# A change to a kernel

A Trainium2 kernel in Tile. Each change is traced through the code before it is run; then its result is given, and at the end why.

## The inputs

From the reference program:

~~~python
D_MODEL = 2048
BATCH = 1
SEQ = 512
DEPTH = 1
ML_HEADS = 8
ML_QK_DIM = D_MODEL // 2 // ML_HEADS
ML_V_DIM = D_MODEL // ML_HEADS
ML_QK_WIDTH = ML_HEADS * ML_QK_DIM
ML_WIDTH = ML_HEADS * ML_V_DIM
GATE_SOFTCAP = 15.0
DN_HEADS = 16
DN_HEAD_DIM = D_MODEL // DN_HEADS
DN_WIDTH = DN_HEADS * DN_HEAD_DIM
CONV_WIDTH = 4
CHUNK = 64
NORM_EPS = 1e-6
IN_SIZES = (ML_QK_WIDTH, ML_QK_WIDTH, ML_WIDTH, ML_WIDTH, ML_WIDTH, ML_HEADS, ML_HEADS,
            3 * DN_WIDTH, DN_WIDTH, DN_HEADS, DN_HEADS,
            D_MODEL, D_MODEL)
IN_DIM = sum(IN_SIZES)
OUT_DIM = ML_WIDTH + DN_WIDTH
kernel_name = "hybrid_mlstm_gdn_gated_merge"
_drawn_inputs = setup_inputs
def setup_inputs(seed: int = 0) -> dict:
    key = jax.random.key(seed)
    ks = jax.random.split(key, 13)
    x = jax.random.normal(ks[0], (BATCH, SEQ, D_MODEL), jnp.float32)
    norm_w = 1.0 + 0.05 * jax.random.normal(ks[1], (DEPTH, D_MODEL), jnp.float32)
    w_in = jax.random.normal(ks[2], (DEPTH, D_MODEL, IN_DIM), jnp.float32) * D_MODEL ** -0.5
    ml_i_bias = 0.1 * jax.random.normal(ks[3], (DEPTH, ML_HEADS), jnp.float32)
    ml_f_bias = 3.0 + 0.5 * jax.random.normal(ks[4], (DEPTH, ML_HEADS), jnp.float32)
    ml_norm_w = 1.0 + 0.05 * jax.random.normal(ks[5], (DEPTH, ML_WIDTH), jnp.float32)
    dn_conv_w = jax.random.normal(ks[6], (DEPTH, CONV_WIDTH, 3 * DN_WIDTH), jnp.float32) * CONV_WIDTH ** -0.5
    dn_a_log = jnp.log(jax.random.uniform(ks[7], (DEPTH, DN_HEADS), jnp.float32, 1.0, 16.0))
    dt = jnp.exp(jax.random.uniform(ks[8], (DEPTH, DN_HEADS), jnp.float32,
                                    math.log(1e-3), math.log(1e-1)))
    dn_dt_bias = dt + jnp.log(-jnp.expm1(-dt))
    dn_norm_w = 1.0 + 0.05 * jax.random.normal(ks[9], (DEPTH, DN_HEAD_DIM), jnp.float32)
    w_out = jax.random.normal(ks[10], (DEPTH, OUT_DIM, D_MODEL), jnp.float32) * OUT_DIM ** -0.5
    final_norm_w = 1.0 + 0.05 * jax.random.normal(ks[11], (D_MODEL,), jnp.float32)
    return {"x": x, "norm_w": norm_w, "w_in": w_in, "ml_i_bias": ml_i_bias,
            "ml_f_bias": ml_f_bias, "ml_norm_w": ml_norm_w, "dn_conv_w": dn_conv_w,
            "dn_a_log": dn_a_log, "dn_dt_bias": dn_dt_bias, "dn_norm_w": dn_norm_w,
            "w_out": w_out, "final_norm_w": final_norm_w}
def setup_inputs(seed=0):
    import zlib
    import numpy as np
    out = dict(_drawn_inputs(seed))
    spreads = {}
    factors = {'ml_i_bias': 64.0, 'ml_norm_w': 8.0, 'dn_norm_w': 4.613}
    for name, (base, spread) in spreads.items():
        noise = np.random.default_rng([zlib.crc32(name.encode()), seed]).standard_normal(out[name].shape)
        drawn = base * np.exp(spread * noise) if base else spread * noise
        out[name] = __import__('jax').numpy.asarray(drawn.astype(out[name].dtype))
    for name, factor in factors.items():
        out[name] = (out[name] * factor).astype(out[name].dtype)
    return out
~~~

## The kernel

This version passes the check below.

~~~python
import math
from contextlib import ExitStack
import concourse.bass as bass
import concourse.tile as tile
from concourse import mybir
from concourse.masks import make_identity
from concourse._compat import with_exitstack
F32 = mybir.dt.float32
F32R = mybir.dt.float32r
AF = mybir.ActivationFunctionType
ALU = mybir.AluOpType
PSUM = mybir.MemoryType.PSUM if hasattr(mybir, "MemoryType") else bass.MemoryType.PSUM
DRAM = bass.MemoryType.DRAM
P = 128
S = 512
NC = S // P
D = 2048
KT = D // P
NB = 256
KP = 2
EPS = 1e-6
CAP = 15.0
MLH, DNH = 8, 16
ML_Q, ML_K, ML_V, ML_O, ML_Z = 0, 1024, 2048, 4096, 6144
ML_I = 8192
DN_Q, DN_K, DN_V, DN_Z = 8208, 10256, 12304, 14352
DN_B = 16400
GATE = 16432
BS = 32
NSYS = 32
UNITS = [("d", 0), ("d", 1), ("m", 0), ("d", 2), ("d", 3), ("m", 1),
         ("d", 4), ("d", 5), ("m", 2), ("d", 6), ("d", 7), ("m", 3)]
@with_exitstack
def hybrid_block(
    ctx: ExitStack,
    tc: tile.TileContext,
    x: bass.AP,
    norm_w: bass.AP,
    w_in: bass.AP,
    ml_i_bias: bass.AP,
    ml_f_bias: bass.AP,
    ml_norm_w: bass.AP,
    dn_conv_w: bass.AP,
    dn_a_log: bass.AP,
    dn_dt_bias: bass.AP,
    dn_norm_w: bass.AP,
    w_out: bass.AP,
    final_norm_w: bass.AP,
    out: bass.AP,
):
    nc = tc.nc
    ctx.enter_context(tc.manual_schedule(engines={mybir.EngineType.PE}))
    V, A, G, T = nc.vector, nc.scalar, nc.gpsimd, nc.tensor
    cp = ctx.enter_context(tc.tile_pool(name="cp", bufs=1))
    wp = ctx.enter_context(tc.tile_pool(name="wp", bufs=4))
    dr = ctx.enter_context(tc.tile_pool(name="dr", bufs=1, space=DRAM))
    rows_d = dr.tile([32, S], F32, tag="rows", name="rows_d")
    h_d = dr.tile([2 * KT, P, S], F32, tag="hd", name="h_d")
    tg_d = dr.tile([NC, P, 2 * D], F32, tag="tgd", name="tg_d")
    ident = cp.tile([P, P], F32, tag="ident", name="ident")
    make_identity(nc, ident)
    ones2 = cp.tile([P, 2], F32, tag="ones2", name="ones2")
    G.memset(ones2, 1.0)
    convc = cp.tile([P, 192], F32, tag="convc", name="convc")
    normc = cp.tile([P, 33], F32, tag="normc", name="normc")
    bia = cp.tile([P, 48], F32, tag="bia", name="bia")
    def load_params(tp, psp):
        nr = tp.tile([33, P], F32, tag="prow", name="nrow")
        nc.scalar.dma_start(nr[0:16, :], norm_w.rearrange("(a p) -> a p", p=P))
        nc.scalar.dma_start(nr[16:32, :], ml_norm_w.rearrange("(a p) -> a p", p=P))
        nc.scalar.dma_start(nr[32:33, :], dn_norm_w.rearrange("(a p) -> a p", p=P))
        cv = dn_conv_w.rearrange("j (a p) -> (j a) p", p=P)
        crs = []
        for i in range(2):
            cr = tp.tile([96, P], F32, tag="crow", name=f"crow{i}", bufs=2)
            nc.scalar.dma_start(cr, cv[i * 96:(i + 1) * 96, :])
            crs.append(cr)
        o = 0
        for ap, n in ((ml_i_bias, MLH), (ml_f_bias, MLH), (dn_a_log, DNH), (dn_dt_bias, DNH)):
            nc.scalar.dma_start(bia[:, o:o + n], ap.partition_broadcast(P))
            o += n
        pt = psp.tile([P, 512], F32, tag="wk", name="pprm")
        T.transpose(pt[:, 0:33], nr, ident[0:33, 0:33])
        for i in range(2):
            T.transpose(pt[:, 64 + 96 * i:160 + 96 * i], crs[i], ident[0:96, 0:96])
        V.tensor_copy(normc[:, 0:16], pt[:, 0:16])
        V.tensor_scalar(out=normc[:, 16:32], in0=pt[:, 16:32], scalar1=0.25, scalar2=None, op0=ALU.mult)
        V.tensor_scalar(out=normc[:, 32:33], in0=pt[:, 32:33], scalar1=0.5, scalar2=None, op0=ALU.mult)
        V.tensor_scalar(out=convc, in0=pt[:, 64:256], scalar1=0.5, scalar2=None, op0=ALU.mult)
    def split_hi(hi, src):
        A.copy(hi, src)
    def split_lo(lo, src, hi):
        V.tensor_tensor(out=lo, in0=src, in1=hi.bitcast(F32), op=ALU.subtract)
    def load_w(ap, nk, ncol):
        with tc.high_priority(offset=4000):
            raw = wp.tile([P, nk, ncol], F32, tag="wr", name="wr")
            hi = wp.tile([P, nk, ncol], F32R, tag="wh", name="wh")
            lo = wp.tile([P, nk, ncol], F32R, tag="wl", name="wl")
            nc.sync.dma_start(raw, ap.rearrange("(k p) n -> p k n", p=P))
            split_hi(hi, raw)
            split_lo(lo, raw, hi)
        return hi, lo
    def win_piece(kt0, col0):
        return load_w(w_in[kt0 * P:(kt0 + KP) * P, col0:col0 + NB], KP, NB)
    clock = {"t": 0}
    active = []
    def start(gen, wait=0):
        active.append([gen, clock["t"] + wait])
    def tick():
        clock["t"] += 1
        for r in list(active):
            if r[1] <= clock["t"]:
                try:
                    r[1] = clock["t"] + (next(r[0]) or 2)
                except StopIteration:
                    active.remove(r)
    ups = ExitStack()
    up = ups.enter_context(tc.tile_pool(name="up", bufs=1, side="right"))
    uh = up.tile([P, KT, S], F32R, tag="uh", name="uh")
    ul = up.tile([P, KT, S], F32R, tag="ul", name="ul")
    pss = ctx.enter_context(ExitStack())
    psj = pss.enter_context(tc.tile_pool(name="psj", bufs=3, space=PSUM))
    psw = pss.enter_context(tc.tile_pool(name="psw", bufs=3, space=PSUM))
    pso = pss.enter_context(tc.tile_pool(name="pso", bufs=2, space=PSUM))
    def proj_cm(col0, before=None):
        ps = [psj.tile([P, S], F32, tag="pj", name="pj") for _ in range(2)]
        for kt0 in range(0, KT, KP):
            hi, lo = win_piece(kt0, col0)
            if before is not None:
                before(kt0)
            for j in range(2):
                for k in range(KP):
                    kt = kt0 + k
                    wsl = slice(j * P, (j + 1) * P)
                    T.matmul(ps[j], hi[:, k, wsl], uh[:, kt, :], start=(kt == 0), stop=False)
                    T.matmul(ps[j], hi[:, k, wsl], ul[:, kt, :], start=False, stop=False)
                    T.matmul(ps[j], lo[:, k, wsl], uh[:, kt, :], start=False, stop=(kt == KT - 1))
                tick()
        return ps
    def proj_tm(col0):
        ps = [psj.tile([P, 2, NB], F32, tag="pj", name="pjt") for _ in range(2)]
        for kt0 in range(0, KT, KP):
            hi, lo = win_piece(kt0, col0)
            for c in range(NC):
                for k in range(KP):
                    kt = kt0 + k
                    o = ps[c // 2][:, c % 2, :]
                    tsl = slice(c * P, (c + 1) * P)
                    T.matmul(o, uh[:, kt, tsl], hi[:, k, :], start=(kt == 0 and c % 2 == 0), stop=False,
                             skip_group_check=True)
                    T.matmul(o, uh[:, kt, tsl], lo[:, k, :], start=False, stop=False, skip_group_check=True)
                    T.matmul(o, ul[:, kt, tsl], hi[:, k, :], start=False, stop=(kt == KT - 1),
                             skip_group_check=True)
                if c % 2:
                    tick()
        return ps
    p0s = ExitStack()
    p0 = p0s.enter_context(tc.tile_pool(name="p0", bufs=1))
    xts = []
    for c in range(NC):
        xt = p0.tile([P, D], F32, tag=f"x{c}", name=f"xt{c}")
        nc.sync.dma_start(xt, x[c * P:(c + 1) * P, :])
        xts.append(xt)
    load_params(p0, psw)
    ss = p0.tile([P, NC], F32, tag="ss", name="ss")
    rs = p0.tile([P, NC], F32, tag="rs", name="rs")
    mhalf = cp.tile([P, NC], F32, tag="mhalf", name="mhalf")
    G.memset(mhalf, -0.5)
    half = cp.tile([P, 2, NC], F32, tag="half", name="half")
    G.memset(half, 0.5)
    for c in range(NC):
        jk = p0.tile([P, D], F32, tag="jk", name="jk", bufs=1)
        A.activation(jk, xts[c], AF.Square, accum_out=ss[:, c:c + 1])
        V.tensor_scalar(out=rs[:, c:c + 1], in0=ss[:, c:c + 1], scalar1=1.0 / D, scalar2=EPS,
                        op0=ALU.mult, op1=ALU.add)
        G.tensor_tensor(out=rs[:, c:c + 1], in0=rs[:, c:c + 1], in1=mhalf[:, c:c + 1], op=ALU.pow)
        V.tensor_scalar(out=xts[c], in0=xts[c], scalar1=rs[:, c:c + 1], scalar2=None, op0=ALU.mult)
    def make_u(kt):
        pool, tg = ((psw, "wk"), (pso, "o"))[kt % 2]
        pt = pool.tile([P, S], F32, tag=tg, name="put")
        for c in range(NC):
            T.transpose(pt[:, c * P:(c + 1) * P], xts[c][:, kt * P:(kt + 1) * P], ident)
        A.activation(uh[:, kt, :], pt, AF.Copy, scale=normc[:, kt:kt + 1])
        V.scalar_tensor_tensor(out=ul[:, kt, :], in0=pt, scalar=normc[:, kt:kt + 1],
                               in1=uh[:, kt, :].bitcast(F32), op0=ALU.mult, op1=ALU.subtract)
    for kt in range(KT):
        make_u(kt)
    p0s.close()
    wks = ExitStack()
    wk = wks.enter_context(tc.tile_pool(name="wkp", bufs=2))
    acol = cp.tile([P, NC, MLH], F32, tag="acol", name="acol")
    emcol = cp.tile([P, NC, MLH], F32, tag="emcol", name="emcol")
    ngam = cp.tile([P, NC, DNH], F32, tag="ngam", name="ngam")
    negeg = cp.tile([P, NC, DNH], F32, tag="negeg", name="negeg")
    beta = cp.tile([P, NC, DNH], F32, tag="beta", name="beta")
    def gates():
        wg = wk.tile([P, KT, 48], F32, tag="aq", name="wg", bufs=4)
        wgh = wk.tile([P, KT, 48], F32R, tag="aq", name="wgh", bufs=4)
        wgl = wk.tile([P, KT, 48], F32R, tag="aq", name="wgl", bufs=4)
        nc.scalar.dma_start(wg[:, :, 0:16], w_in[:, ML_I:ML_I + 16].rearrange("(k p) n -> p k n", p=P))
        nc.scalar.dma_start(wg[:, :, 16:48], w_in[:, DN_B:DN_B + 32].rearrange("(k p) n -> p k n", p=P))
        split_hi(wgh, wg)
        split_lo(wgl, wg, wgh)
        yield 1
        pgt = psw.tile([P, NC, 48], F32, tag="wk", name="pgt")
        for c in range(NC):
            tsl = slice(c * P, (c + 1) * P)
            for kt in range(KT):
                T.matmul(pgt[:, c, :], uh[:, kt, tsl], wgh[:, kt, :], start=(kt == 0), stop=False)
                T.matmul(pgt[:, c, :], uh[:, kt, tsl], wgl[:, kt, :], start=False, stop=False)
                T.matmul(pgt[:, c, :], ul[:, kt, tsl], wgh[:, kt, :], start=False, stop=(kt == KT - 1))
        sml = wk.tile([P, 10, NC, 24], F32, tag="big", name="sml", bufs=3)
        gt = wk.tile([P, NC, 48], F32, tag="big", name="gt", bufs=3)
        V.tensor_copy(gt, pgt)
        tb = sml[:, 0, :, 0:16]
        A.activation(tb, gt[:, :, 16:32], AF.Tanh, scale=0.5)
        V.tensor_scalar(out=beta, in0=tb, scalar1=0.5, scalar2=0.5, op0=ALU.mult, op1=ALU.add)
        cf = sml[:, 1, :, 0:16]
        V.tensor_tensor(out=cf, in0=gt[:, :, 0:16], in1=bia[:, 0:16].unsqueeze(1).to_broadcast([P, NC, 16]), op=ALU.add)
        A.activation(cf, cf, AF.Tanh, scale=1.0 / CAP)
        y, e, z, z2, sr, sp = (sml[:, i] for i in range(2, 8))
        V.tensor_scalar(out=y[:, :, 0:8], in0=cf[:, :, 8:16], scalar1=-CAP, scalar2=None, op0=ALU.mult)
        V.tensor_tensor(out=y[:, :, 8:24], in0=gt[:, :, 32:48], in1=bia[:, 32:48].unsqueeze(1).to_broadcast([P, NC, 16]), op=ALU.add)
        V.tensor_scalar(out=cf[:, :, 0:8], in0=cf[:, :, 0:8], scalar1=CAP, scalar2=None, op0=ALU.mult)
        V.scalar_tensor_tensor(out=e, in0=y, scalar=-1.0, in1=y, op0=ALU.mult, op1=ALU.max)
        A.activation(e, e, AF.Exp, scale=-1.0)
        V.tensor_scalar(out=z, in0=e, scalar1=2.0, scalar2=None, op0=ALU.add)
        V.reciprocal(z, z)
        V.tensor_tensor(out=z, in0=z, in1=e, op=ALU.mult)
        V.tensor_tensor(out=z2, in0=z, in1=z, op=ALU.mult)
        V.tensor_scalar(out=sr, in0=z2, scalar1=2.0 / 17.0, scalar2=2.0 / 15.0, op0=ALU.mult, op1=ALU.add)
        for n in (13, 11, 9, 7, 5, 3, 1):
            V.tensor_tensor(out=sr, in0=sr, in1=z2, op=ALU.mult)
            V.tensor_scalar(out=sr, in0=sr, scalar1=2.0 / n, scalar2=None, op0=ALU.add)
        V.tensor_tensor(out=sr, in0=sr, in1=z, op=ALU.mult)
        V.scalar_tensor_tensor(out=sp, in0=y, scalar=0.0, in1=sr, op0=ALU.max, op1=ALU.add)
        V.tensor_scalar(out=sp[:, :, 0:8], in0=sp[:, :, 0:8], scalar1=-1.0, scalar2=None, op0=ALU.mult)
        ea = sml[:, 8, 0, 0:16]
        A.activation(ea, bia[:, 16:32], AF.Exp)
        V.scalar_tensor_tensor(out=sp[:, :, 8:24], in0=sp[:, :, 8:24], scalar=-1.0,
                               in1=ea.unsqueeze(1).to_broadcast([P, NC, 16]), op0=ALU.mult, op1=ALU.mult)
        yield 10
        pri = psw.tile([P, S], F32, tag="wk", name="pri")
        prf = psw.tile([P, S], F32, tag="wk", name="prf")
        prg = pso.tile([P, S], F32, tag="o", name="prg")
        for c in range(NC):
            tsl = slice(c * P, (c + 1) * P)
            T.transpose(pri[0:MLH, tsl], cf[:, c, 0:8], ident)
            T.transpose(prf[0:MLH, tsl], sp[:, c, 0:8], ident)
            T.transpose(prg[0:DNH, tsl], sp[:, c, 8:24], ident)
        def row(n, name, tag="g"):
            return wk.tile([n, S], F32, tag=tag, name=name, bufs=2 if tag in ("ke", "dm") else 4)
        ir, fr, gr = row(MLH, "ir"), row(MLH, "fr"), row(DNH, "gr", "dm")
        A.copy(ir, pri[0:MLH, :])
        V.tensor_copy(fr, prf[0:MLH, :])
        V.tensor_copy(gr, prg[0:DNH, :])
        msk = row(DNH, "msk", "ke")
        G.memset(msk, 1.0)
        G.memset(msk.rearrange("p (c t) -> p c t", t=P)[:, :, 0:1], 0.0)
        br, mr, gam = row(MLH, "br"), row(MLH, "mr"), row(DNH, "gam", "dm")
        V.tensor_tensor_scan(out=gam, data0=msk, data1=gr, initial=0.0, op0=ALU.mult, op1=ALU.add)
        nc.scalar.dma_start(rows_d[16:32, :], gam)
        V.tensor_tensor_scan(out=br, data0=msk[0:MLH, :], data1=fr, initial=0.0, op0=ALU.mult, op1=ALU.add)
        V.tensor_tensor_scan(out=mr, data0=fr, data1=ir, initial=0.0, op0=ALU.add, op1=ALU.max)
        nr, iw, ar, er = row(MLH, "nr", "ke"), row(MLH, "iw", "vn"), row(MLH, "ar", "vn"), row(MLH, "er", "vn")
        V.tensor_tensor(out=nr, in0=br, in1=mr, op=ALU.subtract)
        V.tensor_tensor(out=ar, in0=ir, in1=br, op=ALU.subtract)
        A.activation(er, mr, AF.Exp, scale=-1.0)
        A.activation(iw[:, 0:P], nr[:, 0:P], AF.Exp)
        for c in range(1, NC):
            A.activation(iw[:, c * P:(c + 1) * P], nr[:, c * P:(c + 1) * P], AF.Exp, bias=mr[:, c * P - 1:c * P])
        nc.scalar.dma_start(rows_d[0:8, :], nr)
        nc.scalar.dma_start(rows_d[8:16, :], iw)
        yield 6
        pc = psw.tile([P, NC, 32], F32, tag="wk", name="pc")
        for c in range(NC):
            tsl = slice(c * P, (c + 1) * P)
            T.transpose(pc[:, c, 16:32], gam[:, tsl], ident[0:DNH, 0:DNH])
            T.transpose(pc[:, c, 0:8], ar[:, tsl], ident[0:MLH, 0:MLH])
            T.transpose(pc[:, c, 8:16], er[:, tsl], ident[0:MLH, 0:MLH])
        A.activation(negeg, pc[:, :, 16:32], AF.Exp)
        V.tensor_scalar(out=ngam, in0=pc[:, :, 16:32], scalar1=-1.0, scalar2=None, op0=ALU.mult)
        V.tensor_scalar(out=negeg, in0=negeg, scalar1=-1.0, scalar2=None, op0=ALU.mult)
        V.tensor_copy(acol, pc[:, :, 0:8])
        V.tensor_copy(emcol, pc[:, :, 8:16])
    NYP, NTB = 3, 2
    yps, tbs, tas = [], [], []
    for i in range(NYP):
        t = wk.tile([P, S + 3], F32, tag=f"yp{i}", name=f"yp{i}", bufs=1)
        G.memset(t[:, 0:3], 0.0)
        yps.append(t)
    for i in range(NTB):
        t = wk.tile([P, NC, P], F32, tag=f"tb{i}", name=f"tb{i}", bufs=1)
        G.memset(t, 0.0)
        tbs.append(t)
        t = wk.tile([64, NC, 64], F32, tag=f"ta{i}", name=f"ta{i}", bufs=1)
        G.memset(t, 0.0)
        tas.append(t)
    cnt = {"yp": 0, "tb": 0}
    def row_bcast(r, name):
        t = wk.tile([P, NC, P], F32, tag="rb", name=name, bufs=3)
        G.dma_start(t.rearrange("p c t -> p (c t)"), rows_d[r, :].partition_broadcast(P))
        return t
    def bc(col, n):
        return col.unsqueeze(2).to_broadcast([P, NC, n])
    def conv_silu(ps, ct, dst):
        yp = yps[cnt["yp"] % NYP]
        cnt["yp"] += 1
        A.copy(yp[:, 3:S + 3], ps)
        V.tensor_scalar(out=dst, in0=yp[:, 3:S + 3], scalar1=convc[:, 144 + ct:145 + ct], scalar2=None, op0=ALU.mult)
        for j in (2, 1, 0):
            V.scalar_tensor_tensor(out=dst, in0=yp[:, j:j + S], scalar=convc[:, 48 * j + ct:48 * j + ct + 1], in1=dst,
                                   op0=ALU.mult, op1=ALU.add)
        th = wk.tile([P, S], F32, tag="th", name="th", bufs=3)
        A.activation(th, dst, AF.Tanh)
        V.scalar_tensor_tensor(out=dst, in0=th, scalar=1.0, in1=dst, op0=ALU.add, op1=ALU.mult)
    def silu2(ps, dst):
        th = wk.tile([P, S], F32, tag="th", name="thz", bufs=3)
        A.copy(dst, ps)
        A.activation(th, ps, AF.Tanh, scale=0.5)
        V.scalar_tensor_tensor(out=dst, in0=th, scalar=1.0, in1=dst, op0=ALU.add, op1=ALU.mult)
    def token_norms(kq, which, u, key):
        sqs = []
        for j in range(2):
            sq = wk.tile([P, S], F32, tag="th", name="sq", bufs=3)
            A.activation(sq, kq[j][:, which, :], AF.Square)
            sqs.append(sq)
        yield 5
        pn = psw.tile([P, 2, NC, 2], F32, tag="wk", name="pn")
        for j in range(2):
            for c in range(NC):
                T.matmul(pn[:, j, c, :], sqs[j][:, c * P:(c + 1) * P], ones2, start=True, stop=True)
        u[key] = pn[:, :, :, 0]
    def dn_front_k(hs, kq, u):
        for j in range(2):
            h = hs[j]
            rb = row_bcast(16 + h, "gb")
            dm = wk.tile([P, NC, P], F32, tag="dm", name="dm")
            G.affine_select(out=dm, in_=rb, pattern=[[0, NC], [1, P]], channel_multiplier=-1, base=0,
                            compare_op=ALU.is_ge, fill=-1e30)
            A.activation(rb, rb, AF.Exp)
            ge = wk.tile([P, NC], F32, tag="ge", name="ge", bufs=4)
            V.tensor_copy(ge, rb[:, :, P - 1])
            for c in range(NC):
                A.activation(dm[:, c, :], dm[:, c, :], AF.Exp, bias=ngam[:, c, h:h + 1])
            u["dm"].append((dm, rb, ge))
        yield from token_norms(kq, 0, u, "k2")
        nk = wk.tile([P, 2, NC], F32, tag="nk", name="nk")
        cs = wk.tile([P, 2, NC], F32, tag="cs", name="cs")
        V.tensor_scalar(out=nk, in0=u["k2"], scalar1=EPS, scalar2=None, op0=ALU.add)
        V.reciprocal(cs, nk)
        for j in range(2):
            V.tensor_tensor(out=cs[:, j, :], in0=cs[:, j, :], in1=beta[:, :, hs[j]], op=ALU.mult)
        u["nk"] = nk
        for j in range(2):
            dm, eg, ge = u["dm"][j]
            G.tensor_tensor(out=dm, in0=dm, in1=bc(cs[:, j, :], P), op=ALU.mult)
            kec = wk.tile([P, NC], F32, tag="kec", name="kec", bufs=4)
            G.tensor_copy(kec, dm[:, :, P - 1])
            u["kec"].append(kec)
        G.tensor_tensor(out=nk, in0=nk, in1=half, op=ALU.pow)
        yield 3
        ld = dr.tile([2 * NC, 4, BS, BS], F32, tag="ld", name="ld", bufs=2)
        for j in range(2):
            aq = wk.tile([P, NC, 2, P], F32, tag="aq", name="aq", bufs=4)
            u["aq"].append(aq)
            pk = psw.tile([P, NC, P], F32, tag="wk", name="pk")
            for c in range(NC):
                tsl = slice(c * P, (c + 1) * P)
                T.matmul(pk[:, c, :], kq[j][:, 0, tsl], kq[j][:, 0, tsl], start=True, stop=True)
            V.tensor_tensor(out=aq[:, :, 0, :], in0=pk, in1=u["dm"][j][0], op=ALU.mult)
            for b in range(4):
                bs = slice(b * BS, (b + 1) * BS)
                G.dma_start(ld[j * NC:(j + 1) * NC, b, :, :].rearrange("c s t -> s c t"), aq[bs, :, 0, bs])
            yield 1
        ls = wk.tile([NSYS, BS, BS], F32, tag="big", name="ls", bufs=3)
        G.dma_start(ls, ld.rearrange("g b s t -> (g b) s t"))
        xi = wk.tile([NSYS, BS, BS], F32, tag="big", name="xi", bufs=3)
        xif = xi.rearrange("p t m -> p (t m)")
        G.memset(xif, 0.0)
        G.memset(xif[:, 0:BS * BS:BS + 1], 1.0)
        yield 4
        for i in range(BS - 1):
            n, m = BS - 1 - i, i + 1
            tmp = wk.tile([NSYS, 256], F32, tag="tmp", name="tmp")
            tv = tmp[:, 0:n * m].rearrange("p (a b) -> p a b", b=m)
            V.tensor_tensor(out=tv, in0=ls[:, i, i + 1:BS].unsqueeze(2).to_broadcast([NSYS, n, m]),
                            in1=xi[:, i, 0:m].unsqueeze(1).to_broadcast([NSYS, n, m]), op=ALU.mult)
            V.tensor_tensor(out=xi[:, i + 1:BS, 0:m], in0=xi[:, i + 1:BS, 0:m], in1=tv, op=ALU.subtract)
            if i % 2:
                yield 1
        xt = wk.tile([NSYS, BS, BS], F32, tag="big", name="xt", bufs=3)
        G.tensor_copy(xt, xi.rearrange("p t m -> p m t"))
        xd = dr.tile([2, 2 * NC, P, BS], F32, tag="xd", name="xd", bufs=2)
        G.dma_start(xd[0].rearrange("g (b t) m -> (g b) t m", t=BS), xi)
        G.dma_start(xd[1].rearrange("g (b t) m -> (g b) t m", t=BS), xt)
        tn = wk.tile([P, 2 * NC, BS], F32, tag="tn", name="tn", bufs=1)
        tt = wk.tile([P, 2 * NC, BS], F32, tag="tt", name="tt", bufs=1)
        G.dma_start(tn, xd[0].rearrange("g p m -> p g m"))
        G.dma_start(tt, xd[1].rearrange("g p m -> p g m"))
        u.update(tn=tn, tt=tt)
    def dn_front_q(hs, kq, u):
        yield from token_norms(kq, 1, u, "q2")
        qe = wk.tile([P, 2, NC], F32, tag="qe", name="qe")
        V.tensor_scalar(out=qe, in0=u["q2"], scalar1=EPS, scalar2=EPS * P, op0=ALU.add, op1=ALU.mult)
        u["qe"] = qe
        for j in range(2):
            pk = psw.tile([P, NC, P], F32, tag="wk", name="pqk")
            for c in range(NC):
                tsl = slice(c * P, (c + 1) * P)
                T.matmul(pk[:, c, :], kq[j][:, 0, tsl], kq[j][:, 1, tsl], start=True, stop=True)
            dm, eg, ge = u["dm"][j]
            V.tensor_tensor(out=u["aq"][j][:, :, 1, :], in0=pk, in1=dm, op=ALU.mult)
            qt = kq[j][:, 1, :].rearrange("p (c t) -> p c t", t=P)
            G.tensor_tensor(out=qt, in0=qt, in1=eg, op=ALU.mult)
            u["qt"].append(qt)
            yield 1
    def dn_back(j, hs, kq, u):
        h = hs[j]
        aq, qt, kec, ge = u["aq"][j], u["qt"][j], u["kec"][j], u["dm"][j][2]
        nk, qe = u["nk"], u["qe"]
        pk = psw.tile([P, NC, P], F32, tag="wk", name="pkt")
        for c in range(NC):
            T.transpose(pk[:, c, :], kq[j][:, 0, c * P:(c + 1) * P], ident)
        ke = wk.tile([P, NC, P], F32, tag="ke", name="ke")
        V.tensor_tensor(out=ke, in0=pk, in1=bc(kec, P), op=ALU.mult)
        yield 1
        pv = psw.tile([P, NC, P], F32, tag="wk", name="pvt")
        for c in range(NC):
            T.transpose(pv[:, c, :], u["vt"][j][:, c * P:(c + 1) * P], ident)
        vn = wk.tile([P, NC, P], F32, tag="vn", name="vn", bufs=4)
        V.tensor_tensor(out=vn, in0=pv, in1=bc(nk[:, j, :], P), op=ALU.mult)
        yield 1
        tnj, ttj = u["tn"][:, j * NC:(j + 1) * NC, :], u["tt"][:, j * NC:(j + 1) * NC, :]
        tb = tbs[cnt["tb"] % NTB]
        ta = tas[cnt["tb"] % NTB]
        cnt["tb"] += 1
        for b in range(4):
            bs = slice(b * BS, (b + 1) * BS)
            G.tensor_copy(tb[bs, :, bs], ttj[bs])
        for b in range(2):
            bs = slice(b * BS, (b + 1) * BS)
            G.tensor_copy(ta[bs, :, bs], tnj[bs])
        p1 = psw.tile([P, NC, BS], F32, tag="wk", name="p1")
        for q in range(2):
            a0, a1 = slice(64 * q, 64 * q + 32), slice(64 * q + 32, 64 * q + 64)
            for c in range(NC):
                T.matmul(p1[a1, c, :], aq[a0, c, 0, a1], tnj[a0, c, :], start=True, stop=True)
        s1 = wk.tile([P, NC, BS], F32, tag="s1", name="s1")
        for q in range(2):
            a1 = slice(64 * q + 32, 64 * q + 64)
            A.mul(s1[a1], p1[a1], -1.0)
        yield 2
        p2 = psw.tile([P, 2, NC, BS], F32, tag="wk", name="p2")
        for c in range(NC):
            for q in range(2):
                a0, a1 = slice(64 * q, 64 * q + 32), slice(64 * q + 32, 64 * q + 64)
                T.matmul(p2[a0, 0, c, :], s1[a1, c, :], ttj[a1, c, :], start=True, stop=True)
            T.matmul(p2[32:64, 1, c, :], ttj[32:64, c, :], s1[32:64, c, :], start=True, stop=True)
        for q in range(2):
            a0, a1 = slice(64 * q, 64 * q + 32), slice(64 * q + 32, 64 * q + 64)
            A.copy(tb[a0, :, a1], p2[a0, 0])
        V.tensor_copy(ta[32:64, :, 0:32], p2[32:64, 1])
        yield 2
        p3 = psw.tile([P, NC, 64], F32, tag="wk", name="p3")
        for c in range(NC):
            T.matmul(p3[64:128, c, :], aq[0:64, c, 0, 64:128], ta[:, c, :], start=True, stop=True)
        s3 = wk.tile([P, NC, 64], F32, tag="s3", name="s3")
        A.mul(s3[64:128], p3[64:128], -1.0)
        yield 2
        p4 = psw.tile([P, NC, 64], F32, tag="wk", name="p4")
        for c in range(NC):
            T.matmul(p4[0:64, c, :], s3[64:128, c, :], tb[64:128, c, 64:128], start=True, stop=True)
        V.tensor_copy(tb[0:64, :, 64:128], p4[0:64])
        yield 2
        po = pso.tile([P, NC, P], F32, tag="o", name="po")
        ssq = wk.tile([P, NC], F32, tag="ssq", name="ssq")
        st = None
        for c in range(NC):
            tsl = slice(c * P, (c + 1) * P)
            if st is None:
                r = vn[:, c, :]
            else:
                pr = psw.tile([P, P], F32, tag="wk", name="pr")
                T.matmul(pr, kq[j][:, 0, tsl], st, start=True, stop=True)
                r = wk.tile([P, P], F32, tag="r", name="r")
                V.scalar_tensor_tensor(out=r, in0=pr, scalar=negeg[:, c, h:h + 1], in1=vn[:, c, :],
                                       op0=ALU.mult, op1=ALU.add)
                T.matmul(po[:, c, :], qt[:, c, :], st, start=True, stop=False)
                yield 2
            pw = psw.tile([P, P], F32, tag="wk", name="pw")
            T.matmul(pw, tb[:, c, :], r, start=True, stop=True)
            w = wk.tile([P, P], F32, tag="w", name="w")
            A.copy(w, pw)
            yield 2
            if c < NC - 1:
                pst = psw.tile([P, P], F32, tag="wk", name="pst")
                T.matmul(pst, ke[:, c, :], w, start=True, stop=True)
                sn = wk.tile([P, P], F32, tag="st", name="st", bufs=4)
                if st is None:
                    V.tensor_copy(sn, pst)
                else:
                    V.scalar_tensor_tensor(out=sn, in0=st, scalar=ge[:, c:c + 1], in1=pst,
                                           op0=ALU.mult, op1=ALU.add)
            T.matmul(po[:, c, :], aq[:, c, 1, :], w, start=(st is None), stop=True)
            if c < NC - 1:
                st = sn
                yield 2
        jk = wk.tile([P, P], F32, tag="jk", name="jk", bufs=1)
        for c in range(NC):
            A.activation(jk, po[:, c, :], AF.Square, accum_out=ssq[:, c:c + 1])
        V.scalar_tensor_tensor(out=ssq, in0=ssq, scalar=1.0 / P, in1=qe[:, j, :], op0=ALU.mult, op1=ALU.add)
        rsd = wk.tile([P, NC], F32, tag="rsd", name="rsd")
        G.tensor_tensor(out=rsd, in0=ssq, in1=mhalf, op=ALU.pow)
        os_ = wk.tile([P, NC, P], F32, tag="os", name="os")
        V.tensor_tensor(out=os_, in0=po, in1=bc(rsd, P), op=ALU.mult)
        yield 5
        pt = psw.tile([P, S], F32, tag="wk", name="pot")
        for c in range(NC):
            T.transpose(pt[:, c * P:(c + 1) * P], os_[:, c, :], ident)
        ht = u["g"][j]
        V.scalar_tensor_tensor(out=ht, in0=pt, scalar=normc[:, 32:33], in1=ht, op0=ALU.mult, op1=ALU.mult)
        G.dma_start(h_d[KT + h], ht)
    def dn_unit(p):
        hs = (2 * p, 2 * p + 1)
        dcol = p * NB
        u = {"aq": [], "qt": [], "kec": [], "vt": [], "g": [], "dm": []}
        kq = [wk.tile([P, 2, S], F32, tag="kq", name=f"kq{h}", bufs=4) for h in hs]
        ps = proj_cm(DN_K + dcol)
        for j in range(2):
            conv_silu(ps[j], 16 + hs[j], kq[j][:, 0, :])
        start(dn_front_k(hs, kq, u), 6 if p == 0 else 0)
        ps = proj_cm(DN_Q + dcol)
        for j in range(2):
            conv_silu(ps[j], hs[j], kq[j][:, 1, :])
        start(dn_front_q(hs, kq, u))
        ps = proj_cm(DN_V + dcol)
        for j in range(2):
            vt = wk.tile([P, S], F32, tag="vn", name="vt", bufs=4)
            conv_silu(ps[j], 32 + hs[j], vt)
            u["vt"].append(vt)
        ps = proj_cm(DN_Z + dcol)
        for j in range(2):
            g = wk.tile([P, S], F32, tag="g", name="gz", bufs=4)
            silu2(ps[j], g)
            u["g"].append(g)
        start(dn_back(0, hs, kq, u), 4)
        start(dn_back(1, hs, kq, u), 5)
    def ml_rec(j, hs, kq, u):
        h = hs[j]
        v1 = u["v1"][j]
        kT, qT = kq[j][:, 0, :], kq[j][:, 1, :]
        em, iwb = u["em"][j]
        psc = psw.tile([P, NC, P], F32, tag="wk", name="psc")
        for c in range(NC):
            tsl = slice(c * P, (c + 1) * P)
            T.matmul(psc[:, c, :], kT[:, tsl], qT[:, tsl], start=True, stop=True)
        qi = qT.rearrange("p (c t) -> p c t", t=P)
        G.tensor_tensor(out=qi, in0=qi, in1=iwb, op=ALU.mult)
        w = wk.tile([P, NC, P], F32, tag="vn", name="wm", bufs=4)
        V.tensor_tensor(out=w, in0=psc, in1=em, op=ALU.mult)
        yield 1
        pk = psw.tile([P, NC, P], F32, tag="wk", name="mpk")
        for c in range(NC):
            T.transpose(pk[:, c, :], kT[:, c * P:(c + 1) * P], ident)
        kw = wk.tile([P, NC, P], F32, tag="ke", name="kw")
        V.tensor_tensor(out=kw, in0=pk, in1=em[:, :, P - 1:P].to_broadcast([P, NC, P]), op=ALU.mult)
        yield 2
        hm = [wk.tile([P, NC, P], F32, tag="os", name="hm") for _ in range(2)]
        c1 = None
        for c in range(NC):
            pn = pso.tile([P, NB + 1], F32, tag="o", name="pnum")
            T.matmul(pn, w[:, c, :], v1[:, c, :], start=True, stop=(c1 is None))
            if c1 is not None:
                T.matmul(pn, qi[:, c, :], c1, start=False, stop=True)
            yield 1
            if c < NC - 1:
                pcs = psw.tile([P, NB + 1], F32, tag="wk", name="pcs")
                T.matmul(pcs, kw[:, c, :], v1[:, c, :], start=True, stop=True)
                cn = wk.tile([P, NB + 1], F32, tag="c1", name="c1")
                if c1 is None:
                    V.tensor_copy(cn, pcs)
                else:
                    V.scalar_tensor_tensor(out=cn, in0=c1, scalar=iwb[:, c, P - 1:P], in1=pcs,
                                           op0=ALU.mult, op1=ALU.add)
                c1 = cn
            jk = wk.tile([P, NB], F32, tag="jk", name="mjk", bufs=1)
            sm = wk.tile([P, 4], F32, tag="sm", name="sm", bufs=4)
            A.activation(jk, pn[:, 0:NB], AF.Square, accum_out=sm[:, 0:1])
            V.tensor_copy(sm[:, 1:2], pn[:, NB:NB + 1])
            V.scalar_tensor_tensor(out=sm[:, 2:3], in0=sm[:, 1:2], scalar=-1.0, in1=sm[:, 1:2],
                                   op0=ALU.mult, op1=ALU.max)
            V.tensor_tensor(out=sm[:, 2:3], in0=sm[:, 2:3], in1=emcol[:, c, h:h + 1], op=ALU.max)
            V.scalar_tensor_tensor(out=sm[:, 2:3], in0=sm[:, 2:3], scalar=EPS, in1=sm[:, 2:3],
                                   op0=ALU.mult, op1=ALU.mult)
            V.scalar_tensor_tensor(out=sm[:, 2:3], in0=sm[:, 0:1], scalar=1.0 / NB, in1=sm[:, 2:3],
                                   op0=ALU.mult, op1=ALU.add)
            G.tensor_tensor(out=sm[:, 3:4], in0=sm[:, 2:3], in1=mhalf[:, 0:1], op=ALU.pow)
            for i in range(2):
                V.tensor_scalar(out=hm[i][:, c, :], in0=pn[:, i * P:(i + 1) * P], scalar1=sm[:, 3:4],
                                scalar2=None, op0=ALU.mult)
            yield 4 if c < NC - 1 else 7
        u["hm"][j] = hm
    def ml_fin(j, hs, u):
        h = hs[j]
        hm = u["hm"][j]
        for i in range(2):
            pt = psw.tile([P, S], F32, tag="wk", name="mpt")
            for c in range(NC):
                T.transpose(pt[:, c * P:(c + 1) * P], hm[i][:, c, :], ident)
            kt = 2 * h + i
            ht = u["g"][j][i]
            V.scalar_tensor_tensor(out=ht, in0=pt, scalar=normc[:, 16 + kt:17 + kt], in1=ht,
                                   op0=ALU.mult, op1=ALU.mult)
            G.dma_start(h_d[kt], ht)
            yield 2
    def ml_both(hs, kq, u):
        for j in range(2):
            yield from ml_rec(j, hs, kq, u)
            yield from ml_fin(j, hs, u)
    def ml_unit(p):
        hs = (2 * p, 2 * p + 1)
        qcol, vcol = p * NB, 2 * p * NB
        u = {"v1": [], "em": [], "g": [], "hm": {}}
        kq = [wk.tile([P, 2, S], F32, tag="kq", name=f"mkq{h}", bufs=4) for h in hs]
        ps = proj_cm(ML_Q + qcol)
        for j in range(2):
            A.mul(kq[j][:, 1, :], ps[j], float(P) ** -0.5)
        ps = proj_cm(ML_K + qcol)
        for j in range(2):
            A.copy(kq[j][:, 0, :], ps[j])
        for j in range(2):
            g = [wk.tile([P, S], F32, tag="g", name="mg", bufs=4) for _ in range(2)]
            ps = proj_cm(ML_Z + vcol + j * NB)
            for i in range(2):
                silu2(ps[i], g[i])
            ps = proj_cm(ML_O + vcol + j * NB)
            for i in range(2):
                th = wk.tile([P, S], F32, tag="th", name="tho", bufs=3)
                A.activation(th, ps[i], AF.Tanh, scale=0.5)
                V.scalar_tensor_tensor(out=g[i], in0=th, scalar=1.0, in1=g[i], op0=ALU.add, op1=ALU.mult)
            u["g"].append(g)
        for j in range(2):
            ps = proj_tm(ML_V + vcol + j * NB)
            v1 = wk.tile([P, NC, NB + 1], F32, tag="aq", name="v1", bufs=4)
            G.memset(v1[:, :, NB:NB + 1], 1.0)
            for i in range(2):
                A.copy(v1[:, 2 * i:2 * i + 2, 0:NB], ps[i])
            u["v1"].append(v1)
            h = hs[j]
            rb = row_bcast(h, "nrb")
            iwb = row_bcast(8 + h, "iwb")
            em = wk.tile([P, NC, P], F32, tag="dm", name="em")
            G.affine_select(out=em, in_=rb, pattern=[[0, NC], [1, P]], channel_multiplier=-1, base=0,
                            compare_op=ALU.is_ge, fill=-1e30)
            for c in range(NC):
                A.activation(em[:, c, :], em[:, c, :], AF.Exp, bias=acol[:, c, h:h + 1])
            u["em"].append((em, iwb))
        start(ml_both(hs, kq, u), 5)
    start(gates())
    for kind, p in UNITS:
        (dn_unit if kind == "d" else ml_unit)(p)
    hh, hl = {}, {}
    def load_h(pool, base):
        hh[base] = pool.tile([P, KT, S], F32R, tag="hh", name=f"hh{base}")
        hl[base] = pool.tile([P, KT, S], F32R, tag="hl", name=f"hl{base}")
        for k in range(KT):
            raw = wp.tile([P, S], F32, tag="wr", name="hr")
            nc.sync.dma_start(raw, h_d[base + k])
            split_hi(hh[base][:, k, :], raw)
            split_lo(hl[base][:, k, :], raw, hh[base][:, k, :])
            yield 2
    h1s = ctx.enter_context(ExitStack())
    closed = False
    for b in range(2 * D // NB):
        ps = proj_tm(GATE + b * NB)
        for i in range(2):
            tg = wp.tile([P, 2, NB], F32, tag="tg", name="tgs", bufs=3)
            A.activation(tg, ps[i], AF.Tanh, scale=0.5)
            G.dma_start(tg_d[2 * i:2 * i + 2, :, b * NB:(b + 1) * NB].rearrange("c p n -> p c n"), tg)
        if not active and not closed:
            closed = True
            wks.close()
            h1p = h1s.enter_context(tc.tile_pool(name="h1p", bufs=1))
            start(load_h(h1p, 0))
            bp = h1s.enter_context(tc.tile_pool(name="bp", bufs=1))
            hf = bp.tile([P, NC, D], F32, tag="hf", name="hf")
            for c in range(NC):
                G.dma_start(hf[:, c, :], x[c * P:(c + 1) * P, :])
    while active:
        tick()
    ups.close()
    h2p = h1s.enter_context(tc.tile_pool(name="h2p", bufs=1, side="right"))
    ssf = bp.tile([P, NC, 4], F32, tag="ssf", name="ssf")
    NO = 512
    banks = (((psj, "pj"),) * 3 + ((psw, "wk"),), ((psw, "wk"),) * 2 + ((pso, "o"),) * 2)
    start(load_h(h2p, KT))
    for nb in range(D // NO):
        nsl = slice(nb * NO, (nb + 1) * NO)
        for br in range(2):
            base = br * KT
            ps = [pool.tile([P, NO], F32, tag=t, name="py") for pool, t in banks[br]]
            for kt in range(KT):
                hi, lo = load_w(w_out[(base + kt) * P:(base + kt + 1) * P, nsl], 1, NO)
                for c in range(NC):
                    tsl = slice(c * P, (c + 1) * P)
                    T.matmul(ps[c], hh[base][:, kt, tsl], hi[:, 0, :], start=(kt == 0), stop=False)
                    T.matmul(ps[c], hh[base][:, kt, tsl], lo[:, 0, :], start=False, stop=False)
                    T.matmul(ps[c], hl[base][:, kt, tsl], hi[:, 0, :], start=False, stop=(kt == KT - 1))
                    if c % 2:
                        tick()
            for c in range(NC):
                tg = wp.tile([P, NO], F32, tag="tg", name="tgl", bufs=3)
                G.dma_start(tg, tg_d[c, :, br * D + nb * NO:br * D + (nb + 1) * NO])
                V.scalar_tensor_tensor(out=tg, in0=tg, scalar=1.0, in1=ps[c], op0=ALU.add, op1=ALU.mult)
                V.scalar_tensor_tensor(out=hf[:, c, nsl], in0=tg, scalar=0.5, in1=hf[:, c, nsl],
                                       op0=ALU.mult, op1=ALU.add)
                if br == 1:
                    jk = wp.tile([P, NO], F32, tag="tg", name="fjk", bufs=3)
                    A.activation(jk, hf[:, c, nsl], AF.Square, accum_out=ssf[:, c, nb:nb + 1])
    fw = []
    for nb in range(D // NO):
        f = wp.tile([P, NO], F32, tag=("wr", "wh", "wl", "wr")[nb], name=f"fw{nb}")
        nc.sync.dma_start(f, final_norm_w[nb * NO:(nb + 1) * NO].partition_broadcast(P))
        fw.append(f)
    rf = bp.tile([P, NC], F32, tag="rf", name="rf")
    for c in range(NC):
        V.reduce_sum(out=rf[:, c:c + 1], in_=ssf[:, c, :], axis=mybir.AxisListType.X)
        V.tensor_scalar(out=rf[:, c:c + 1], in0=rf[:, c:c + 1], scalar1=1.0 / D, scalar2=EPS,
                        op0=ALU.mult, op1=ALU.add)
        G.tensor_tensor(out=rf[:, c:c + 1], in0=rf[:, c:c + 1], in1=mhalf[:, 0:1], op=ALU.pow)
        for nb in range(D // NO):
            nsl = slice(nb * NO, (nb + 1) * NO)
            V.scalar_tensor_tensor(out=hf[:, c, nsl], in0=hf[:, c, nsl], scalar=rf[:, c:c + 1], in1=fw[nb],
                                   op0=ALU.mult, op1=ALU.mult)
        nc.sync.dma_start(out[c * P:(c + 1) * P, :], hf[:, c, :])
_INS = ["x", "norm_w", "w_in", "ml_i_bias", "ml_f_bias", "ml_norm_w", "dn_conv_w",
        "dn_a_log", "dn_dt_bias", "dn_norm_w", "w_out", "final_norm_w"]
def kernel(**inputs):
    import numpy as _np
    import concourse.bacc as _bacc
    from concourse.bass_utils import run_bass_kernel_spmd as _run
    nc = _bacc.Bacc("TRN2", target_bir_lowering=False, num_devices=1)
    arrays, args = {}, []
    for name in _INS:
        a = _np.ascontiguousarray(inputs[name])
        if name != "final_norm_w":
            a = a.reshape(a.shape[1:])
        arrays[f"in_{name}_dram"] = a
        args.append(nc.dram_tensor(f"in_{name}_dram", a.shape, mybir.dt.from_np(a.dtype), kind="ExternalInput").ap())
    out = nc.dram_tensor("out_0_dram", (S, D), F32, kind="ExternalOutput").ap()
    with tile.TileContext(nc) as tc:
        hybrid_block(tc, *args, out)
    r = _run(nc, [arrays], core_ids=[0])
    return r.results[0]["out_0_dram"].reshape(1, S, D)
~~~

## The check

Each version is built for the chip and then run in the instruction-level simulator with its race detector on. The run must end, and the outputs must be finite and agree with the reference within bounds. A version can fail by a data race, a semaphore race, a deadlock, NaN or inf, wrong values, a read of memory that it has not written, or a refusal by the build. The simulator fills memory that was never written with NaN and refuses most reads of bytes that still belong to an earlier tile. Tile gives a tile its slot at its first write; tiles of one tag take their slots in the order in which the code first writes them, while other ready work may be reordered; a deadlock over slots is found when the kernel is built.

## Change 1, to the kernel above

~~~diff
--- before.py
+++ after.py
@@ -18,6 +18,9 @@
 KT = D // P
 NB = 256
 KP = 2
+NO = 512
+NRAW, NSPL = 4, 4
+RAHEAD, SAHEAD = 4, 2
 EPS = 1e-6
 CAP = 15.0
 MLH, DNH = 8, 16
@@ -49,7 +52,7 @@
     out: bass.AP,
 ):
     nc = tc.nc
-    ctx.enter_context(tc.manual_schedule(engines={mybir.EngineType.PE}))
+    ctx.enter_context(tc.manual_schedule(engines={mybir.EngineType.PE, mybir.EngineType.DVE, mybir.EngineType.Activation, mybir.EngineType.Pool}))
     V, A, G, T = nc.vector, nc.scalar, nc.gpsimd, nc.tensor
     cp = ctx.enter_context(tc.tile_pool(name="cp", bufs=1))
     wp = ctx.enter_context(tc.tile_pool(name="wp", bufs=4))
@@ -91,17 +94,44 @@
         A.copy(hi, src)
     def split_lo(lo, src, hi):
         V.tensor_tensor(out=lo, in0=src, in1=hi.bitcast(F32), op=ALU.subtract)
-    def load_w(ap, nk, ncol):
-        with tc.high_priority(offset=4000):
-            raw = wp.tile([P, nk, ncol], F32, tag="wr", name="wr")
-            hi = wp.tile([P, nk, ncol], F32R, tag="wh", name="wh")
-            lo = wp.tile([P, nk, ncol], F32R, tag="wl", name="wl")
-            nc.sync.dma_start(raw, ap.rearrange("(k p) n -> p k n", p=P))
-            split_hi(hi, raw)
-            split_lo(lo, raw, hi)
-        return hi, lo
-    def win_piece(kt0, col0):
-        return load_w(w_in[kt0 * P:(kt0 + KP) * P, col0:col0 + NB], KP, NB)
+    plan = []
+    for kind, p in UNITS:
+        if kind == "d":
+            cols = [b + p * NB for b in (DN_K, DN_Q, DN_V, DN_Z)]
+        else:
+            c0 = 2 * p * NB
+            cols = [ML_Q + p * NB, ML_K + p * NB, ML_Z + c0, ML_O + c0, ML_Z + c0 + NB, ML_O + c0 + NB,
+                    ML_V + c0, ML_V + c0 + NB]
+        plan += [("i", c, k) for c in cols for k in range(0, KT, KP)]
+    plan += [("i", GATE + b * NB, k) for b in range(2 * D // NB) for k in range(0, KT, KP)]
+    plan += [("o", nb * NO, br * KT + k) for nb in range(D // NO) for br in range(2) for k in range(KT)]
+    raws, parts = [], []
+    used = [0]
+    def load_raw():
+        kind, c, k = plan[len(raws)]
+        if kind == "i":
+            src, nk, n = w_in[k * P:(k + KP) * P, c:c + NB], KP, NB
+        else:
+            src, nk, n = w_out[k * P:(k + 1) * P, c:c + NO], 1, NO
+        raw = wp.tile([P, nk, n], F32, tag="wr", name="wr", bufs=NRAW)
+        nc.sync.dma_start(raw, src.rearrange("(k p) n -> p k n", p=P))
+        raws.append((raw, nk, n))
+    def split_next():
+        raw, nk, n = raws[len(parts)]
+        hi = wp.tile([P, nk, n], F32R, tag="wh", name="wh", bufs=NSPL)
+        lo = wp.tile([P, nk, n], F32R, tag="wl", name="wl", bufs=NSPL)
+        split_hi(hi, raw)
+        split_lo(lo, raw, hi)
+        parts.append((hi, lo))
+    def next_w(kind, c, k):
+        i = used[0]
+        assert plan[i] == (kind, c, k)
+        used[0] += 1
+        while len(raws) < min(len(plan), i + RAHEAD + 1):
+            load_raw()
+        while len(parts) < min(len(plan), i + SAHEAD + 1):
+            split_next()
+        return parts[i]
     clock = {"t": 0}
     active = []
     def start(gen, wait=0):
@@ -125,7 +155,7 @@
     def proj_cm(col0, before=None):
         ps = [psj.tile([P, S], F32, tag="pj", name="pj") for _ in range(2)]
         for kt0 in range(0, KT, KP):
-            hi, lo = win_piece(kt0, col0)
+            hi, lo = next_w("i", col0, kt0)
             if before is not None:
                 before(kt0)
             for j in range(2):
@@ -140,7 +170,7 @@
     def proj_tm(col0):
         ps = [psj.tile([P, 2, NB], F32, tag="pj", name="pjt") for _ in range(2)]
         for kt0 in range(0, KT, KP):
-            hi, lo = win_piece(kt0, col0)
+            hi, lo = next_w("i", col0, kt0)
             for c in range(NC):
                 for k in range(KP):
                     kt = kt0 + k
@@ -692,7 +722,6 @@
     ups.close()
     h2p = h1s.enter_context(tc.tile_pool(name="h2p", bufs=1, side="right"))
     ssf = bp.tile([P, NC, 4], F32, tag="ssf", name="ssf")
-    NO = 512
     banks = (((psj, "pj"),) * 3 + ((psw, "wk"),), ((psw, "wk"),) * 2 + ((pso, "o"),) * 2)
     start(load_h(h2p, KT))
     for nb in range(D // NO):
@@ -701,7 +730,7 @@
             base = br * KT
             ps = [pool.tile([P, NO], F32, tag=t, name="py") for pool, t in banks[br]]
             for kt in range(KT):
-                hi, lo = load_w(w_out[(base + kt) * P:(base + kt + 1) * P, nsl], 1, NO)
+                hi, lo = next_w("o", nb * NO, base + kt)
                 for c in range(NC):
                     tsl = slice(c * P, (c + 1) * P)
                     T.matmul(ps[c], hh[base][:, kt, tsl], hi[:, 0, :], start=(kt == 0), stop=False)
~~~

### Trace

1. The diff, hunk by hunk.
 - Constants: `NO`, `NRAW, NSPL = 4, 4` and `RAHEAD, SAHEAD = 4, 2`.
 - `manual_schedule` grows from PE to PE, DVE, Activation and Pool.
 - `load_w`/`win_piece` become `plan`, `load_raw`, `split_next` and `next_w` on tags `wr`, `wh`, `wl` (4 slots each). The `high_priority` block is gone.
 - `proj_cm`, `proj_tm` and the output loop call `next_w`. The late `NO = 512` is removed.

2. Does `plan` match the calls? A "d" unit calls K, Q, V, Z. An "m" unit calls Q, K, Z0, O0, Z1, O1, V0, V1. Then come 16 GATE blocks, then `nb`, `br`, `kt` with row tile `br * KT + k`. The call `next_w("o", nb * NO, base + kt)` has the same tuple, so the assert holds throughout. Shapes match too: `[P, 2, 256]` and `[P, 1, 512]`, both 2 KiB per partition, the size `wr` had before.

3. Can `wr` lock up?
 - Call 0 loads raws 0 to 4 before any split. Raw 4 needs raw 0's slot. Only the sync queue waits, while ACT and DVE reach split 0 on their own queues.
 - Middle call i loads raw i+4 into a slot whose raw was split at an earlier call (i+1 at call i-1, so raw i is done).
 - The last calls are clipped by `min(len(plan), ...)`.
 - `load_h` also takes `wr`. Two raws (i+3, i+4) are unsplit at a tick, which leaves two slots, and each `hr` is split at once. This closes on the `split_hi`/`split_lo` pair inside `load_h`.

4. Can `wh`/`wl` lock up? At call i part i+2 takes the slot of part i-2, whose matmuls were emitted two calls earlier. PE order agrees, so it closes.

5. The schedule hunk remains. With ACT, DVE and Pool kept in code order, a first write that waits for a slot stalls its engine. If the old holder's last reader stands later in code on an engine stalled behind it, nothing moves. So each rotating tag needs its holders counted in ticks.

6. Tick counts. `tick()` in `proj_cm` is inside the `j` loop: 8 pieces × 2 = 16 ticks. `proj_tm` also gives 16. A "d" unit is 64 ticks, an "m" unit 128. `dn_back` takes about 35 ticks after its start wait. `ml_rec` runs 1+2, then 1+4 three times, then 1+7 = 26, and `ml_fin` 4, so `ml_both` is 60 after `start(..., 5)`.

7. Tags that close:
 - `kq` (4 slots): m0's first write comes 80 ticks after d0 ends, and `dn_back` is done by about 40.
 - `aq` (4): d3's first write is near T+89 (T = end of m0), and m0's `v1` tiles are done by about T+65.
 - `vn` (4): two `vt` plus two `vn` fill it exactly. At T+48 one live `wm` plus two `vt` fit.
 - `th` (3): two `sq` live five ticks, with no third writer in that window.
 - PSUM `wk`: in the generators every tile is consumed in the step that fills it. `o`: two `po`, and `ml_both` is over before the next pair.

8. `rb`, `bufs=3`, is next. In m0, `row_bcast(h, "nrb")` is consumed at once by `affine_select`. `iwb` is stored by `u["em"].append((em, iwb))` and read until `scalar=iwb[:, c, P - 1:P]` at c = 2. So `iwb0` and `iwb1` are both live at T, leaving one slot.

9. d2 follows m0. Its K projection ends at T+16, and `start(dn_front_k(hs, kq, u), 6 if p == 0 else 0)` has wait 0 for p = 2. It first runs at tick T+17 and emits two `row_bcast(16 + h, "gb")` in one step. The first takes the free slot. The second needs `iwb0` or `iwb1` released, because gb0 itself is held for `dn_front_q`.

10. When is `iwb0` last read? `ml_rec(0)` runs at T+5, T+6, T+8 (c=0), T+9, T+13 (c=1), T+14, T+18 (c=2), T+19. The step at T+19 emits `V.scalar_tensor_tensor(out=cn, in0=c1, scalar=iwb[:, c, P - 1:P], ...)` for c = 2. `iwb1` is read later still, from T+35 on.

11. Does some engine order put T+17 ahead of T+19? In the T+17 step, j = 1 has `V.tensor_copy(ge, rb[:, :, P - 1])` on DVE. It needs `rb` of j = 1, whose `G.dma_start` waits for `iwb0`. On DVE, now in code order, that copy stands before the T+19 `scalar_tensor_tensor` that releases `iwb0`. The chain closes: gb1 DMA → release of `iwb0` → DVE at T+19 → DVE copy `ge` → gb1 DMA. It holds even if the Pool DMA itself could be moved, since DVE alone closes it.

12. Did the earlier version have the same cycle? There only PE was fixed. The `ge` copy could be passed over on DVE while `cn` of c = 2 ran, and PE needs nothing from gb1 at T+17. The new engine list creates the cycle.

13. `dm` (2 slots) has the same shape. `em0` is last read at T+6, but `em1` only when `ml_rec(1)` starts at T+35. The second `G.affine_select(out=dm, ...)` at T+17 waits for it. ACT's `A.activation(dm[:, c, :], ...)` then holds back later `split_hi` calls and so PE. This is a second cycle, met just after the first.

14. Earlier units: d0 and d1 hold two `rb` and two `dm`, released by `dn_front_q` near tick 39 of each unit, before the next `dn_front_k`. `gates` ends at tick 18, and d0's front waits until 22. So d2 after m0 is the first failing place.

15. Values, operand rules and space show nothing new: the weight tiles keep their sizes and dtypes, and the splits keep engine and memory. The forecast is a cycle over slots, independent of timing because it follows from code order, and found when the kernel is built.

Verdict before the run: it deadlocks (chance of passing: 5 in 100).

### Result

The version deadlocked.

~~~text
DeadlockException: Deadlock detected!
Tile gb_4493 (needed by I-4494, InstDMACopy from kernel.py::332) is waiting for a slot of tag 'rb' of pool 'wkp' (bufs=3); all of that tag's slots are held by gb_4480, iwb_3982, iwb_4240.
Tile wr_4592 (needed by I-4593, InstDMACopy from kernel.py::117) is waiting for a slot of tag 'wr' (without tag= or offset=, a tile's tag is its name) of pool 'wp' (bufs=4); all of that tag's slots are held by wr_4432, wr_4468, wr_4519, wr_4552.
If the tiles on a line above must be live at the same time, raise bufs= for their tag or give some of them another tag.
  line 781, in kernel: with tile.TileContext(nc) as tc:
~~~

## Trying a fix

Step 11 found it: gb_4493 is the second gain row of d2, iwb_3982 and iwb_4240 are m0's rows, gb_4480 the first. `rb` needs four slots and, by step 13, `dm` three; a third split slot pays for both. wr_4592 only queues behind.

~~~diff
--- before.py
+++ after.py
@@ -20,5 +20,5 @@
 KP = 2
 NO = 512
-NRAW, NSPL = 4, 4
+NRAW, NSPL = 4, 3
 RAHEAD, SAHEAD = 4, 2
 EPS = 1e-6
@@ -280,5 +280,5 @@
             T.transpose(prg[0:DNH, tsl], sp[:, c, 8:24], ident)
         def row(n, name, tag="g"):
-            return wk.tile([n, S], F32, tag=tag, name=name, bufs=2 if tag in ("ke", "dm") else 4)
+            return wk.tile([n, S], F32, tag=tag, name=name, bufs={"ke": 2, "dm": 3}.get(tag, 4))
         ir, fr, gr = row(MLH, "ir"), row(MLH, "fr"), row(DNH, "gr", "dm")
         A.copy(ir, pri[0:MLH, :])
@@ -329,5 +329,5 @@
     cnt = {"yp": 0, "tb": 0}
     def row_bcast(r, name):
-        t = wk.tile([P, NC, P], F32, tag="rb", name=name, bufs=3)
+        t = wk.tile([P, NC, P], F32, tag="rb", name=name, bufs=4)
         G.dma_start(t.rearrange("p c t -> p (c t)"), rows_d[r, :].partition_broadcast(P))
         return t
@@ -366,5 +366,5 @@
             h = hs[j]
             rb = row_bcast(16 + h, "gb")
-            dm = wk.tile([P, NC, P], F32, tag="dm", name="dm")
+            dm = wk.tile([P, NC, P], F32, tag="dm", name="dm", bufs=3)
             G.affine_select(out=dm, in_=rb, pattern=[[0, NC], [1, P]], channel_multiplier=-1, base=0,
                             compare_op=ALU.is_ge, fill=-1e30)
@@ -681,5 +681,5 @@
             rb = row_bcast(h, "nrb")
             iwb = row_bcast(8 + h, "iwb")
-            em = wk.tile([P, NC, P], F32, tag="dm", name="em")
+            em = wk.tile([P, NC, P], F32, tag="dm", name="em", bufs=3)
             G.affine_select(out=em, in_=rb, pattern=[[0, NC], [1, P]], channel_multiplier=-1, base=0,
                             compare_op=ALU.is_ge, fill=-1e30)
@@ -750,5 +750,6 @@
     fw = []
     for nb in range(D // NO):
-        f = wp.tile([P, NO], F32, tag=("wr", "wh", "wl", "wr")[nb], name=f"fw{nb}")
+        f = wp.tile([P, NO], F32, tag=("wr", "wh", "wl", "wr")[nb], name=f"fw{nb}",
+                    bufs=(NRAW, NSPL, NSPL, NRAW)[nb])
         nc.sync.dma_start(f, final_norm_w[nb * NO:(nb + 1) * NO].partition_broadcast(P))
         fw.append(f)
~~~

At T+17 four `rb` and three `dm` tiles are live, and each now has a slot. The two added slots take 4096 bytes per partition; one slot fewer of `wh` and of `wl` returns them. Part i+2 then takes the slot of part i-1, whose matmuls stand earlier in code. Counts of the other tags close, including `aq` and `g`. The remaining risk is a miscounted tag or a race exposed by the new order. Chance of passing: 82 in 100.

The patched version passed the check.

The run confirms that the patched version builds and passes; it was not run on a chip. The patch cures the fault and keeps the four-engine list, `RAHEAD` and `SAHEAD`. "A third split slot pays for both" is false: the fourth slot of `wh` and of `wl` pays, which leaves three slots of each, for the part in use and the two splits ahead. No run tested the `dm` hunks or the `fw` `bufs` alone, so neither is proven.

## Why change 1 failed

The rule is the code's order plus the slot count: a first write may wait for a slot only if the readers that must release it do not themselves wait for that write, through their inputs or through the code order of their engines. The fault comes from the grown `manual_schedule` list together with the tag's `bufs`. The same tiles stand in the passing kernel. There only PE was fixed, so other ready work could go first on DVE, Activation and Pool.

On a chip. The build stops while the instructions are being ordered, so no program exists and nothing reaches a chip.

The trace in hindsight. The forecast was right. Steps 8 to 11 decided it, and the message lists exactly the holders that they name.

Step 13 is false in one number: "`em1` only when `ml_rec(1)` starts at T+35". The `kw` product reads it again one step later, so its last read is at T+36. The `dm` cycle named there stands in the code, but no run showed it: the first version stopped at `rb`, and the patched version gave `dm` its third slot at the same time.

The result bears out step 14, that the "d" unit after the first "m" unit is where it fails. Neither the trace nor the try rested on left-out lines.

To carry over. When a change puts more engines into code order, list for each rotating tag the holders that outlive the next unit's first writes, and follow each holder's last reader back through its inputs and through the code order of its engine: nothing on that path may need the waiting tile.
